# A change to a kernel

A Trainium2 kernel in Tile. Each change is traced through the code before it is run; then its result is given, and at the end why.

## The inputs

From the reference program:

~~~python
D_MODEL = 1024
BATCH = 1
SEQ = 512
DEPTH = 2
DA_HEADS = 4
DA_QK_DIM = 64
DA_V_DIM = 2 * DA_QK_DIM
RET_HEADS = 4
RET_QK_DIM = 64
RET_V_DIM = 64
RET_CHUNK = 128
SC_WIDTH = 256
SC_GROUPS = 4
CONV_W = 3
D_FF = 2816
REL_BUCKETS = 32
REL_MAX_DIST = 128
ROPE_THETA = 10000.0
Q_BLOCK = 128
EPS = 1e-6
N_BRANCH = 3
DA_QK_W = DA_HEADS * 2 * DA_QK_DIM
DA_V_W = DA_HEADS * DA_V_DIM
RET_QK_W = RET_HEADS * RET_QK_DIM
RET_V_W = RET_HEADS * RET_V_DIM
IN_SPLITS = (DA_QK_W, DA_QK_W, DA_V_W,
             RET_QK_W, RET_QK_W, RET_V_W, RET_V_W,
             SC_WIDTH, SC_WIDTH, SC_WIDTH,
             N_BRANCH * D_MODEL)
IN_WIDTH = 2 * DA_QK_W + DA_V_W + 2 * RET_QK_W + 2 * RET_V_W + 3 * SC_WIDTH + N_BRANCH * D_MODEL
kernel_name = "hybrid_gated_diffattn_retention_shortconv"
_drawn_inputs = setup_inputs
def setup_inputs(seed: int = 0) -> dict:
    key = jax.random.key(seed)
    ks = jax.random.split(key, 24)
    f32 = jnp.float32
    nrm = lambda k, shape, s: jax.random.normal(k, shape, f32) * s
    gain = lambda k, shape: 1.0 + 0.05 * jax.random.normal(k, shape, f32)
    return {
        "x": nrm(ks[0], (BATCH, SEQ, D_MODEL), 1.0),
        "rel_bias": nrm(ks[1], (REL_BUCKETS, DA_HEADS), 0.5),
        "norm_mix_g": gain(ks[2], (DEPTH, D_MODEL)),
        "w_in": nrm(ks[3], (DEPTH, D_MODEL, IN_WIDTH), D_MODEL ** -0.5),
        "b_gate": nrm(ks[4], (DEPTH, N_BRANCH * D_MODEL), 0.02),
        "da_q_norm_g": gain(ks[5], (DEPTH, DA_QK_DIM)),
        "da_k_norm_g": gain(ks[6], (DEPTH, DA_QK_DIM)),
        "da_lambda": nrm(ks[7], (DEPTH, 4, DA_QK_DIM), 0.1),
        "da_subln_g": gain(ks[8], (DEPTH, DA_V_DIM)),
        "ret_norm_g": gain(ks[9], (DEPTH, RET_V_DIM)),
        "sc_conv_w": nrm(ks[10], (DEPTH, CONV_W, SC_WIDTH), CONV_W ** -0.5),
        "sc_conv_b": nrm(ks[11], (DEPTH, SC_WIDTH), 0.02),
        "w_branch_da": nrm(ks[12], (DEPTH, DA_V_W, D_MODEL), DA_V_W ** -0.5),
        "w_branch_ret": nrm(ks[13], (DEPTH, RET_V_W, D_MODEL), RET_V_W ** -0.5),
        "w_branch_sc": nrm(ks[14], (DEPTH, SC_WIDTH, D_MODEL), SC_WIDTH ** -0.5),
        "w_out": nrm(ks[15], (DEPTH, D_MODEL, D_MODEL), 0.5 * D_MODEL ** -0.5),
        "norm_ffn_g": gain(ks[16], (DEPTH, D_MODEL)),
        "w_ffn_in": nrm(ks[17], (DEPTH, D_MODEL, 2 * D_FF), D_MODEL ** -0.5),
        "ffn_conv_w": nrm(ks[18], (DEPTH, CONV_W, D_FF), CONV_W ** -0.5),
        "ffn_conv_b": nrm(ks[19], (DEPTH, D_FF), 0.02),
        "w_ffn_out": nrm(ks[20], (DEPTH, D_FF, D_MODEL), 0.5 * D_FF ** -0.5),
    }
def setup_inputs(seed=0):
    import zlib
    import numpy as np
    out = dict(_drawn_inputs(seed))
    spreads = {}
    factors = {'b_gate': 8.0,
     'da_q_norm_g': 3.538,
     'da_k_norm_g': 3.935,
     'da_subln_g': 3.94,
     'ret_norm_g': 4.405,
     'sc_conv_b': 7.136,
     'ffn_conv_b': 7.273}
    for name, (base, spread) in spreads.items():
        noise = np.random.default_rng([zlib.crc32(name.encode()), seed]).standard_normal(out[name].shape)
        drawn = base * np.exp(spread * noise) if base else spread * noise
        out[name] = __import__('jax').numpy.asarray(drawn.astype(out[name].dtype))
    for name, factor in factors.items():
        out[name] = (out[name] * factor).astype(out[name].dtype)
    return out
~~~

## The kernel

This version passes the check below. Lines that stand in the diff are not repeated here, as marked.

~~~python
import math
from contextlib import ExitStack
import numpy as np
import concourse.bass as bass
import concourse.tile as tile
from concourse import mybir
from concourse.masks import make_identity
# ... lines 8 to 13 stand in the diff
PSUM = bass.MemoryType.PSUM
DRAM = bass.MemoryType.DRAM
P = 128
D = 1024
S = 512
DEPTH = 2
KT = D // P
ST = S // P
H = 4
DFF = 2816
FT = DFF // P
GROUPS = (8, 7, 7)
BUCKETS = 32
# ... lines 27 to 64 stand in the diff
            raw = wp.tile([P, n], F32, tag="raw", name="raw_" + name, padded_shape=[P, D])
            nc.sync.dma_start(raw, src)
            hi = wp.tile([P, n], F32R, tag="hi", name="hi_" + name, padded_shape=[P, D])
            lo = wp.tile([P, n], F32R, tag="lo", name="lo_" + name, padded_shape=[P, D])
            A.copy(hi, raw)
            V.tensor_tensor(lo, raw, hi.bitcast(F32), ALU.subtract)
        return hi, lo
    def mm3(o, a, b, start, stop):
        T.matmul(o, a[0], b[0], start=start, stop=False)
        T.matmul(o, a[0], b[1], start=False, stop=False)
        T.matmul(o, a[1], b[0], start=False, stop=stop)
    def split(src, hi, lo, g=None):
        if g is None:
            A.copy(hi, src)
            V.tensor_tensor(lo, src, hi.bitcast(F32), ALU.subtract)
        else:
            A.activation(hi, src, AF.Copy, scale=g)
            V.scalar_tensor_tensor(lo, src, g, hi.bitcast(F32), ALU.mult, ALU.subtract)
        return hi, lo
    def split2(src, t, g=None):
        n = src.shape[-1]
        return split(src, t[:, 0, :n], t[:, 1, :n], g)
    ident = cp.tile([P, P], F32, name="ident")
# ... lines 88 to 95 stand in the diff
    pars = []
    for l in range(DEPTH):
        p_ = cp.tile([P, NPAR], F32, name=f"par{l}")
        nc.scalar.dma_start(p_, par[l])
# ... lines 100 to 106 stand in the diff
    rb = cp.tile([BUCKETS + 1, H], F32, name="rb")
    V.memset(rb[BUCKETS : BUCKETS + 1], -BIG)
    nc.scalar.dma_start(rb[:BUCKETS], relb)
    cuts = ((0, 512), (512, 640))
    oh = []
    for a, b in cuts:
        t = temp(f"oh{a}", b - a)[: BUCKETS + 1]
        nc.scalar.dma_start(t, onehot[:, a:b])
        oh.append(t)
    bias_t = cp.tile([P, H, S], F32, name="bias_t")
    for h in range(H):
        rbb = temp(f"rbb{h}", P)[: BUCKETS + 1]
        V.tensor_copy(rbb, rb[:, h : h + 1].broadcast_to([BUCKETS + 1, P]))
        skew = dr.tile([P * 640], F32, name=f"skew{h}")
        for (a, b), o in zip(cuts, oh):
            ps = aux(f"psb{h}_{a}")
            T.matmul(ps[:, : b - a], rbb, o, start=True, stop=True)
            line = temp(f"line{h}_{a}", b - a)
            V.tensor_copy(line, ps[:, : b - a])
            nc.scalar.dma_start(skew.rearrange("(p n) -> p n", n=640)[:, a:b], line)
        src = skew[127 : 127 + 639 * P].rearrange("(p n) -> p n", n=639)
        nc.scalar.dma_start(bias_t[:, h], src[:, :S])
# ... lines 129 to 134 stand in the diff
        ss = temp(f"ss{name}")
        for k in range(KT):
            g = pt[:, which + k : which + k + 1]
            hi = cp.tile([P, S], F32R, tag=f"xh{k}", name=f"xh{k}_{name}")
            lo = cp.tile([P, S], F32R, tag=f"xl{k}", name=f"xl{k}_{name}")
            xg.append(split(x[k], hi, lo, g))
            if k == 0:
                A.activation(ss, x[k], AF.Square)
            else:
                sq = temp(f"sq{k}{name}")
                A.activation(sq, x[k], AF.Square)
                V.tensor_tensor(ss, ss, sq, ALU.add)
        ps = aux(f"pss{name}")
        for st in range(ST):
            T.matmul(ps[:, st : st + 1], ss[:, st * P : (st + 1) * P], ones[:, 0:1], start=True, stop=True)
# ... lines 150 to 162 stand in the diff
        for k, xk in enumerate(xg):
            sl = slice(k * P, (k + 1) * P)
            mm3(ps, (w[0][:, sl], w[1][:, sl]), xk, k == 0, k == len(xg) - 1)
    def rms_cols(sq, n, scale, name):
        ms = small(n, f"ms{name}")
        V.tensor_reduce(ms, sq, AX.X, ALU.add)
# ... lines 169 to 175 stand in the diff
        for st in range(ST):
            T.transpose(ps[:, st * P : (st + 1) * P], src(st), ident)
        return ps
    def conv(dst, padt, wcol, bcol):
        A.activation(dst, padt[:, 2 : S + 2], AF.Identity, bias=bcol, scale=wcol(2))
        V.scalar_tensor_tensor(dst, padt[:, 1 : S + 1], wcol(1), dst, ALU.mult, ALU.add)
        V.scalar_tensor_tensor(dst, padt[:, 0:S], wcol(0), dst, ALU.mult, ALU.add)
    def layer(l):
        pt = pars[l]
        L = f"L{l}"
# ... lines 186 to 192 stand in the diff
        A.activation(ls, ls, AF.Exp)
        nlam = sp.tile([P, 1], F32, tag="nlam", name=f"nlam{L}", bufs=2)
        V.tensor_tensor(nlam, ls[:, 1:2], ls[:, 0:1], ALU.subtract)
        V.tensor_scalar(nlam, nlam, -lam_init, None, ALU.add)
        xg, r, rB = norm_x(l, G_MIX, f"m{L}")
        r2 = small(4, f"r2{L}")
        V.tensor_tensor(r2, r, r, ALU.mult)
        V.tensor_scalar(r2, r2, 1.0 / 64, None, ALU.mult)
        rh = small(4, f"rh{L}")
        V.tensor_scalar(rh, r, 0.5, None, ALU.mult)
        rqk = sp.tile([P, ST, 2, 2], F32, tag="rqk", name=f"rqk{L}", bufs=2)
# ... lines 204 to 221 stand in the diff
                            (hi[:, sl], lo[:, sl]),
                            k == 0,
                            k == KT - 1,
# ... lines 225 to 274 stand in the diff
                qs = slice(i * P, (i + 1) * P)
                z = small(2, f"z{nm}")
                e = []
# ... lines 278 to 310 stand in the diff
                po.rearrange("p (g d) -> p g d", d=P),
# ... lines 312 to 447 stand in the diff
            project(y, ps, w)
            V.scalar_tensor_tensor(x[e], ps, 0.5, x[e], ALU.mult, ALU.add)
        xg, r, rB = norm_x(l, G_FFN, f"f{L}")
        f0 = 0
        for grp, width in enumerate(GROUPS):
            act = []
            for fi in range(width):
                f = f0 + fi
                ps = main(f"pg{f}{L}")
                project(xg, ps, weights(wf[l, 2 * f], f"fg{L}{f}"))
                padt = pads[f % 2]
                V.tensor_tensor(padt[:, 2 : S + 2], ps, rB, ALU.mult)
                c = temp(f"c{f}{L}")
                wc = FF_W + 3 * f
                conv(c, padt, lambda t: pt[:, wc + t : wc + t + 1], pt[:, FF_B + f : FF_B + f + 1])
                th = temp(f"fth{f}{L}")
                A.activation(th, c, AF.Tanh, scale=0.5)
                V.scalar_tensor_tensor(c, th, 1.0, c, ALU.add, ALU.mult)
                ps = main(f"pu{f}{L}")
                project(xg, ps, weights(wf[l, 2 * f + 1], f"fu{L}{f}"))
# ... lines 468 to 479 stand in the diff
                ps = main(f"p2{grp}{d}{L}")
                project(act, ps, w)
                V.scalar_tensor_tensor(x[d], ps, 0.5, x[d], ALU.mult, ALU.add)
                if l == DEPTH - 1 and grp == len(GROUPS) - 1:
                    nc.sync.dma_start(out[:, d], x[d])
            f0 += width
    for l in range(DEPTH):
        layer(l)
def _consts():
    f = np.float32
    onehot = np.zeros((BUCKETS + 1, 640), f)
    half = BUCKETS // 2
    for n in range(640):
        dist = 511 - n
        if dist < 0:
            onehot[BUCKETS, n] = -1.0
            continue
        b = dist
        if dist >= half:
            b = half + int(math.log(dist / half) / math.log(MAX_DIST / half) * (BUCKETS - half))
            b = min(b, BUCKETS - 1)
        onehot[b, n] = -1.0
    inv = (f(10000.0) ** (-np.arange(32, dtype=f) / f(32))).astype(f)
    ang = (np.arange(S, dtype=f)[:, None] * inv[None, :]).astype(f).astype(np.float64)
    cs, sn = np.cos(ang), np.sin(ang)
    table = np.stack([np.concatenate([cs, cs], 1), np.concatenate([-sn, sn], 1)], 0).astype(f)
# ... lines 506 to 534 stand in the diff
    a["w2"] = cols(i["w_ffn_out"], KT)
    par = np.zeros((DEPTH, P, NPAR), np.float32)
    par[:, :, G_MIX : G_MIX + 8] = i["norm_mix_g"].reshape(DEPTH, KT, P).transpose(0, 2, 1)
    par[:, :, G_FFN : G_FFN + 8] = i["norm_ffn_g"].reshape(DEPTH, KT, P).transpose(0, 2, 1)
    par[:, :, B_GATE : B_GATE + 24] = i["b_gate"].reshape(DEPTH, 24, P).transpose(0, 2, 1)
    par[:, :, G_Q] = np.concatenate([i["da_q_norm_g"]] * 2, 1)
    par[:, :, G_K] = np.concatenate([i["da_k_norm_g"]] * 2, 1)
    par[:, :, G_SUB] = i["da_subln_g"]
    par[:, :, G_RET] = np.concatenate([i["ret_norm_g"]] * 2, 1)
    par[:, :, SC_W : SC_W + 6] = i["sc_conv_w"].reshape(DEPTH, 3, 2, P).transpose(0, 3, 2, 1).reshape(DEPTH, P, 6)
    par[:, :, SC_B : SC_B + 2] = i["sc_conv_b"].reshape(DEPTH, 2, P).transpose(0, 2, 1)
    par[:, :, FF_W : FF_W + 66] = i["ffn_conv_w"].reshape(DEPTH, 3, FT, P).transpose(0, 3, 2, 1).reshape(DEPTH, P, 66)
    par[:, :, FF_B : FF_B + 22] = i["ffn_conv_b"].reshape(DEPTH, FT, P).transpose(0, 2, 1)
    a["par"] = par
    a["lamp"] = C(i["da_lambda"])
# ... lines 550 to 556 stand in the diff
    arrays = _layout({k: np.asarray(v) for k, v in inputs.items()})
    nc = _bacc.Bacc("TRN2", target_bir_lowering=False, num_devices=1)
    maps, args = {}, []
    for name in _ORDER:
        a = arrays[name]
        maps[f"in_{name}"] = a
        args.append(nc.dram_tensor(f"in_{name}", a.shape, mybir.dt.from_np(a.dtype), kind="ExternalInput").ap())
    args.append(nc.dram_tensor("out_0", (P, KT, S), F32, kind="ExternalOutput").ap())
    with tile.TileContext(nc) as tc:
        trunk(tc, *args)
    r = _run(nc, [maps], core_ids=[0])
    got = r.results[0]["out_0"]
    return np.ascontiguousarray(got.transpose(1, 0, 2).reshape(D, S).T)[None]
~~~

## The check

Each version is built for the chip and then run in the instruction-level simulator with its race detector on. The run must end, and the outputs must be finite and agree with the reference within bounds. A version can fail by a data race, a semaphore race, a deadlock, NaN or inf, wrong values, a read of memory that it has not written, or a refusal by the build. The simulator fills memory that was never written with NaN and refuses most reads of bytes that still belong to an earlier tile. Tile gives a tile its slot at its first write; tiles of one tag take their slots in the order in which the code first writes them, while other ready work may be reordered; a deadlock over slots is found when the kernel is built.

## Change 1, to the kernel above

~~~diff
--- before.py
+++ after.py
@@ -8,6 +8,7 @@
 from concourse._compat import with_exitstack
 F32 = mybir.dt.float32
 F32R = mybir.dt.float32r
+I32 = mybir.dt.int32
 AF = mybir.ActivationFunctionType
 ALU = mybir.AluOpType
 AX = mybir.AxisListType
@@ -27,38 +28,48 @@
 MAX_DIST = 128
 EPS = 1e-6
 BIG = 1.0e30
-NCH = 5
 NTU = 30
+GAP = 4
+RATIO = 1.0
 G_MIX, G_FFN, B_GATE, G_Q, G_K, G_SUB, G_RET = 0, 8, 16, 40, 41, 42, 43
 SC_W, SC_B, FF_W, FF_B, NPAR = 44, 50, 52, 118, 140
 @with_exitstack
-def trunk(ctx, tc, xT, wn, wt, wb, wo, wf, w2, par, lamp, relb, onehot, mask, rope, gtab, out):
+def trunk(ctx, tc, xT, wr, wh, wt, wda, wret, wsc, wo, wf, w2, par, lamp, relb, onehot, mask, rope, gtab, out):
     nc = tc.nc
     V, A, G, T = nc.vector, nc.scalar, nc.gpsimd, nc.tensor
     cp = ctx.enter_context(tc.tile_pool(name="cp", bufs=1))
     wp = ctx.enter_context(tc.tile_pool(name="wp", bufs=3))
     tp = ctx.enter_context(tc.tile_pool(name="tp", bufs=1))
     sp = ctx.enter_context(tc.tile_pool(name="sp", bufs=4))
-    pm = ctx.enter_context(tc.tile_pool(name="pm", bufs=4, space=PSUM))
-    pa = ctx.enter_context(tc.tile_pool(name="pa", bufs=4, space=PSUM))
+    pm = ctx.enter_context(tc.tile_pool(name="pm", bufs=8, space=PSUM))
     dr = ctx.enter_context(tc.tile_pool(name="dr", bufs=1, space=DRAM))
     def temp(name, w=S):
         return tp.tile([P, w], F32, tag="s", name=name, bufs=7, padded_shape=[P, S])
     def gslot(name):
-        return tp.tile([P, S], F32, tag="g", name=name, bufs=6)
-    def pair(tag, bufs):
-        def make(name, w=S):
-            return tp.tile([P, 2, w], F32R, tag=tag, name=name, bufs=bufs, padded_shape=[P, 2, S])
-        return make
-    pairN, pairO, pairA = pair("N", 4), pair("om", 8), pair("aT", 2)
-    def quad(name):
-        return tp.tile([P, 4, S], F32R, tag="Q", name=name, bufs=2)
+        return tp.tile([P, S], F32, tag="g", name=name, bufs=10)
+    def pairN(name):
+        return tp.tile([P, 2, S], F32R, tag="N", name=name, bufs=15)
+    def pairA(name, w=S):
+        return tp.tile([P, 2, w], F32R, tag="aT", name=name, bufs=2, padded_shape=[P, 2, S])
+    def wide(name, dt=F32R):
+        return tp.tile([P, ST, 256], dt, tag="N", name=name, bufs=15)
+    def run(steps):
+        for _ in steps:
+            pass
+    def weave(first, second, n):
+        due = 0.0
+        for _ in first:
+            due += n
+            while due >= 1.0:
+                next(second, None)
+                due -= 1.0
+        run(second)
     def small(n, name):
         return sp.tile([P, n], F32, tag=f"s{n}", name=name)
     def main(name):
-        return pm.tile([P, S], F32, tag="main", name=name)
+        return pm.tile([P, S], F32, tag="ps", name=name)
     def aux(name):
-        return pa.tile([P, S], F32, tag="aux", name=name)
+        return pm.tile([P, S], F32, tag="ps", name=name)
     def weights(src, name):
         n = src.shape[1]
         with tc.high_priority():
@@ -88,8 +99,6 @@
     make_identity(nc, ident)
     ones = cp.tile([P, P], F32, name="ones")
     G.memset(ones, 1.0)
-    mhalf = cp.tile([P, 8], F32, name="mhalf")
-    G.memset(mhalf, -0.5)
     x = [cp.tile([P, S], F32, name=f"x{k}") for k in range(KT)]
     for k in range(KT):
         nc.scalar.dma_start(x[k], xT[:, k])
@@ -100,7 +109,7 @@
         pars.append(p_)
     rope_t = cp.tile([P, 2, ST, 64], F32, name="rope_t")
     nc.scalar.dma_start(rope_t, rope)
-    gtab_t = cp.tile([P, 4, ST, 2], F32, name="gtab_t")
+    gtab_t = cp.tile([P, ST, 8], F32, name="gtab_t")
     nc.scalar.dma_start(gtab_t, gtab)
     mask_t = cp.tile([P, P], F32, name="mask_t")
     nc.scalar.dma_start(mask_t, mask)
@@ -129,6 +138,14 @@
     pads = [cp.tile([P, S + 2], F32, name=f"pad{i}") for i in range(2)]
     for t in pads:
         G.memset(t[:, 0:2], 0.0)
+    def rsqrt(f, v, n, name):
+        t = small(n, f"nt{name}")
+        V.tensor_scalar(t.bitcast(I32), v.bitcast(I32), 1, None, ALU.logical_shift_right)
+        V.tensor_scalar(f.bitcast(I32), t.bitcast(I32), -1.0, float(0x5F3759DF), ALU.mult, ALU.add)
+        for _ in range(3):
+            V.scalar_tensor_tensor(t, f, -0.5, f, ALU.mult, ALU.mult)
+            V.tensor_tensor(t, t, v, ALU.mult)
+            V.scalar_tensor_tensor(f, t, 1.5, f, ALU.add, ALU.mult)
     def norm_x(l, which, name):
         pt = pars[l]
         xg = []
@@ -150,13 +167,13 @@
         ms = small(4, f"ms{name}")
         V.tensor_scalar(ms, ps[:, 0:4], 1.0 / D, EPS, ALU.mult, ALU.add)
         r = sp.tile([P, 4], F32, tag="r", name=f"r{name}", bufs=2)
-        G.tensor_tensor(r, ms, mhalf[:, 0:4], ALU.pow)
+        rsqrt(r, ms, 4, name)
         diag = temp(f"diag{name}")
         for st in range(ST):
             V.tensor_scalar(diag[:, st * P : (st + 1) * P], ident, r[:, st : st + 1], None, ALU.mult)
         pr = aux(f"pr{name}")
         T.matmul(pr, ones, diag, start=True, stop=True)
-        rB = sp.tile([P, S], F32, tag="rB", name=f"rB{name}", bufs=2)
+        rB = sp.tile([P, S], F32, tag="rB", name=f"rB{name}", bufs=1)
         A.copy(rB, pr)
         return xg, r, rB
     def project(xg, ps, w):
@@ -169,7 +186,7 @@
         s = scale if isinstance(scale, float) else scale
         V.tensor_scalar(ms, ms, s, EPS, ALU.mult, ALU.add)
         f = small(n, f"f{name}")
-        G.tensor_tensor(f, ms, mhalf[:, 0:n], ALU.pow)
+        rsqrt(f, ms, n, name)
         return f
     def transposes(src, name):
         ps = aux(name)
@@ -186,7 +203,7 @@
         lam_init = 0.8 - 0.6 * math.exp(-0.3 * l)
         lpt = temp(f"lam{L}", 256).rearrange("p (a d) -> p a d", d=64)
         nc.scalar.dma_start(lpt, lamp[l].partition_broadcast(P))
-        lp = small(128, f"lp{L}").rearrange("p (a d) -> p a d", a=2)
+        lp = temp(f"lp{L}", 128).rearrange("p (a d) -> p a d", a=2)
         V.tensor_tensor(lp, lpt[:, 0::2], lpt[:, 1::2], ALU.mult)
         ls = small(2, f"ls{L}")
         V.tensor_reduce(ls, lp, AX.X, ALU.add)
@@ -204,18 +221,17 @@
         rb_ = r.unsqueeze(2).broadcast_to([P, ST, 2])
         V.tensor_scalar(rqk[:, :, 0], rb_, -0.125, None, ALU.mult)
         V.tensor_scalar(rqk[:, :, 1], rb_, 1.0, None, ALU.mult)
-        rret = sp.tile([P, 4, ST, 2], F32, tag="rret", name=f"rret{L}", bufs=2)
-        for c in range(4):
-            V.tensor_tensor(rret[:, c], gtab_t[:, c], rb_, ALU.mult)
-        def natural(c, evacuate):
-            ps = [main(f"pn{c}{st}{L}") for st in range(ST)]
+        rret = sp.tile([P, ST, 8], F32, tag="rret", name=f"rret{L}", bufs=2)
+        V.tensor_tensor(rret, gtab_t, r.unsqueeze(2).broadcast_to([P, ST, 8]), ALU.mult)
+        def natural(src, w, name, evacuate):
+            ps = [main(f"pn{name}{st}")[:, :w] for st in range(ST)]
             for u in range(4):
-                hi, lo = weights(wn[l, c, u], f"n{L}{c}{u}")
+                hi, lo = weights(src[u], f"n{name}{u}")
                 for st in range(ST):
                     cols = slice(st * P, (st + 1) * P)
                     for j in range(2):
                         k = 2 * u + j
-                        sl = slice(j * S, (j + 1) * S)
+                        sl = slice(j * w, (j + 1) * w)
                         mm3(
                             ps[st],
                             (xg[k][0][:, cols], xg[k][1][:, cols]),
@@ -225,50 +241,64 @@
                         )
                     if u == 3:
                         evacuate(st, ps[st])
-        ret = []
+                yield
+        rr = []
+        g8 = lambda t: t.rearrange("p (g d) -> p g d", d=64)
+        def evacuate_rqk(st, ps):
+            pre = temp(f"pre{st}{L}")
+            V.tensor_tensor(g8(pre), g8(ps), rret[:, st].unsqueeze(2).broadcast_to([P, 8, 64]), ALU.mult)
+            t = gslot(f"rr{st}{L}")
+            tb = temp(f"tb{st}{L}")
+            cs = rope_t[:, 0, st].unsqueeze(1).broadcast_to([P, 8, 64])
+            sn = rope_t[:, 1, st].unsqueeze(1).broadcast_to([P, 8, 64])
+            V.tensor_tensor(g8(t), g8(pre), cs, ALU.mult)
+            V.tensor_tensor(g8(tb)[:, :, 0:32], g8(pre)[:, :, 32:64], sn[:, :, 0:32], ALU.mult)
+            V.tensor_tensor(g8(tb)[:, :, 32:64], g8(pre)[:, :, 0:32], sn[:, :, 32:64], ALU.mult)
+            V.tensor_tensor(t, t, tb, ALU.add)
+            rr.append(t)
+        run(natural(wr[l, 0], S, f"rqk{L}", evacuate_rqk))
+        rv = (wide(f"rvh{L}"), wide(f"rvl{L}"))
+        sg = wide(f"sg{L}", F32)
+        def evacuate_rvg(st, ps):
+            A.activation(sg[:, st], ps[:, 256:512], AF.Tanh, scale=rh[:, st : st + 1])
+            split(ps[:, 0:256], rv[0][:, st], rv[1][:, st], r[:, st : st + 1])
+            V.scalar_tensor_tensor(sg[:, st], sg[:, st], 1.0, ps[:, 256:512], ALU.add, ALU.mult)
+        run(natural(wr[l, 1], S, f"rvg{L}", evacuate_rvg))
+        qkv = [None] * H
         def head_chunk(h):
-            nat = tp.tile([P, ST, 256], F32, tag="N", name=f"nat{h}{L}", bufs=4)
+            nat = wide(f"nat{h}{L}", F32)
             v = pairN(f"v{h}{L}")
-            pre = temp(f"pre{h}{L}")
+            ms = small(16, f"msqk{h}{L}")
             def evacuate(st, ps):
                 nm = f"{h}{st}{L}"
                 sl = slice(st * P, (st + 1) * P)
+                A.copy(nat[:, st], ps[:, 0:256])
                 sq = temp(f"sq{nm}", 256)
                 A.activation(sq, ps[:, 0:256], AF.Square)
-                f = rms_cols(sq.rearrange("p (g d) -> p g d", d=64), 4, r2[:, st : st + 1], f"qk{nm}")
-                V.tensor_tensor(f, f, rqk[:, st].rearrange("p a b -> p (a b)"), ALU.mult)
-                V.tensor_tensor(
-                    nat[:, st].rearrange("p (g d) -> p g d", d=64),
-                    ps[:, 0:256].rearrange("p (g d) -> p g d", d=64),
-                    f.unsqueeze(2).broadcast_to([P, 4, 64]),
-                    ALU.mult,
-                )
                 split(ps[:, 256:384], v[:, 0, sl], v[:, 1, sl], r[:, st : st + 1])
-                V.tensor_tensor(
-                    pre[:, sl].rearrange("p (g d) -> p g d", d=64),
-                    ps[:, 384:512].rearrange("p (g d) -> p g d", d=64),
-                    rret[:, h, st].unsqueeze(2).broadcast_to([P, 2, 64]),
-                    ALU.mult,
-                )
-            natural(h, evacuate)
-            rr = gslot(f"rr{h}{L}")
-            tb = temp(f"tb{h}{L}")
-            v4 = lambda t: t.rearrange("p (s g d) -> p s g d", s=ST, d=64)
-            cs = rope_t[:, 0].unsqueeze(2).broadcast_to([P, ST, 2, 64])
-            sn = rope_t[:, 1].unsqueeze(2).broadcast_to([P, ST, 2, 64])
-            V.tensor_tensor(v4(rr), v4(pre), cs, ALU.mult)
-            V.tensor_tensor(v4(tb)[:, :, :, 0:32], v4(pre)[:, :, :, 32:64], sn[:, :, :, 0:32], ALU.mult)
-            V.tensor_tensor(v4(tb)[:, :, :, 32:64], v4(pre)[:, :, :, 0:32], sn[:, :, :, 32:64], ALU.mult)
-            V.tensor_tensor(rr, rr, tb, ALU.add)
-            ret.append(rr)
-            return nat, v
+                V.tensor_reduce(ms[:, 4 * st : 4 * st + 4], g8(sq), AX.X, ALU.add)
+            qkv[h] = nat, v
+            yield from natural(wh[l, h], 384, f"h{h}{L}", evacuate)
+            m4 = ms.rearrange("p (s g) -> p s g", g=4)
+            V.tensor_tensor(m4, m4, r2.unsqueeze(2).broadcast_to([P, ST, 4]), ALU.mult)
+            V.tensor_scalar(ms, ms, EPS, None, ALU.add)
+            f = small(16, f"fqk{h}{L}")
+            rsqrt(f, ms, 16, f"qk{h}{L}")
+            yield
+            V.tensor_tensor(f, f, rqk.rearrange("p s a b -> p (s a b)"), ALU.mult)
+            n4 = nat.rearrange("p s (g d) -> p (s g) d", d=64)
+            V.tensor_tensor(n4, n4, f.unsqueeze(2).broadcast_to([P, 16, 64]), ALU.mult)
         om = [None] * KT
-        def attention(h, nat, v):
-            qk = quad(f"qk{h}{L}")
+        def attention(h):
+            nat, v = qkv[h]
+            qk = []
             for n, gc in ((0, G_Q), (1, G_K)):
                 ps = transposes(lambda st: nat[:, st, n * P : (n + 1) * P], f"pt{n}{h}{L}")
-                split(ps, qk[:, 2 * n], qk[:, 2 * n + 1], pt[:, gc : gc + 1])
+                qk.append(split2(ps, pairN(f"qk{n}{h}{L}"), pt[:, gc : gc + 1]))
+            q, k = qk
+            yield
             po = aux(f"po{h}{L}")
+            zs = small(4, f"zs{h}{L}")
             for i in range(ST):
                 W = (i + 1) * P
                 nm = f"{h}{i}{L}"
@@ -278,33 +308,37 @@
                 for m in range(2):
                     rows = slice(m * 64, (m + 1) * 64)
                     pS = aux(f"pS{m}{nm}")
-                    mm3(
-                        pS[:, :W],
-                        (qk[rows, 0, qs], qk[rows, 1, qs]),
-                        (qk[rows, 2, :W], qk[rows, 3, :W]),
-                        True,
-                        True,
-                    )
+                    mm3(pS[:, :W], (q[0][rows, qs], q[1][rows, qs]), (k[0][rows, :W], k[1][rows, :W]), True, True)
                     s_ = temp(f"s{m}{nm}", W)
                     mn = small(1, f"mn{m}{nm}")
                     V.tensor_tensor_reduce(s_, pS[:, :W], bias_t[:, h, S - W : S], 1.0, 3.0e38, ALU.add, ALU.min, mn)
                     A.activation(s_, s_, AF.Exp, bias=mn, scale=-1.0, accum_out=z[:, m : m + 1])
                     e.append(s_)
-                V.reciprocal(z, z)
-                V.tensor_tensor(z[:, 1:2], z[:, 1:2], nlam, ALU.mult)
-                V.tensor_scalar(e[1], e[1], z[:, 1:2], None, ALU.mult)
-                V.scalar_tensor_tensor(e[0], e[0], z[:, 0:1], e[1], ALU.mult, ALU.add)
+                yield
+                c = small(2, f"c{nm}")
+                V.reciprocal(c, z)
+                V.tensor_copy(zs[:, i : i + 1], c[:, 0:1])
+                V.scalar_tensor_tensor(c[:, 1:2], c[:, 1:2], nlam, z[:, 0:1], ALU.mult, ALU.mult)
+                V.scalar_tensor_tensor(e[0], e[1], c[:, 1:2], e[0], ALU.mult, ALU.add)
                 pT = aux(f"pT{nm}")
                 for J in range(i + 1):
                     T.transpose(pT[:, J * P : (J + 1) * P], e[0][:, J * P : (J + 1) * P], ident)
                 ah, al = split2(pT[:, :W], pairA(f"aT{nm}"))
+                yield
                 for J in range(i + 1):
                     js = slice(J * P, (J + 1) * P)
                     mm3(po[:, qs], (ah[:, js], al[:, js]), (v[:, 0, js], v[:, 1, js]), J == 0, J == i)
             sq = temp(f"sqo{h}{L}")
             A.activation(sq, po, AF.Square)
-            f = rms_cols(sq.rearrange("p (g d) -> p g d", d=P), 4, 1.0 / P, f"o{h}{L}")
-            V.tensor_scalar(f, f, 1.0 - lam_init, None, ALU.mult)
+            ms = small(4, f"mso{h}{L}")
+            V.tensor_reduce(ms, sq.rearrange("p (g d) -> p g d", d=P), AX.X, ALU.add)
+            V.tensor_tensor(ms, ms, zs, ALU.mult)
+            V.tensor_tensor(ms, ms, zs, ALU.mult)
+            V.tensor_scalar(ms, ms, 1.0 / P, EPS, ALU.mult, ALU.add)
+            f = small(4, f"fo{h}{L}")
+            rsqrt(f, ms, 4, f"o{h}{L}")
+            yield
+            V.scalar_tensor_tensor(f, f, 1.0 - lam_init, zs, ALU.mult, ALU.mult)
             on = temp(f"on{h}{L}")
             V.tensor_tensor(
                 on.rearrange("p (g d) -> p g d", d=P),
@@ -312,136 +346,154 @@
                 f.unsqueeze(2).broadcast_to([P, 4, P]),
                 ALU.mult,
             )
+            yield
             ps = transposes(lambda st: on[:, st * P : (st + 1) * P], f"pto{h}{L}")
-            om[h] = split2(ps, pairO(f"om{h}{L}"), pt[:, G_SUB : G_SUB + 1])
-        c0 = head_chunk(0)
-        c1 = head_chunk(1)
-        attention(0, *c0)
-        c2 = head_chunk(2)
-        attention(1, *c1)
-        c3 = head_chunk(3)
-        attention(2, *c2)
-        rv = quad(f"rv{L}").rearrange("p (a b) s -> p a (b s)", a=2).rearrange("p a (s e) -> p a s e", s=ST)
-        sg = tp.tile([P, ST, 256], F32, tag="N", name=f"sg{L}", bufs=4)
-        def evacuate_ret(st, ps):
-            split(ps[:, 0:256], rv[:, 0, st], rv[:, 1, st], r[:, st : st + 1])
-            A.activation(sg[:, st], ps[:, 256:512], AF.Tanh, scale=rh[:, st : st + 1])
-            V.scalar_tensor_tensor(sg[:, st], sg[:, st], 1.0, ps[:, 256:512], ALU.add, ALU.mult)
-        natural(4, evacuate_ret)
-        attention(3, *c3)
-        for p in range(2):
-            kn = split2(ret[2 + p], pairN(f"kn{p}{L}"))
-            rT = quad(f"rT{p}{L}")
-            for n, c in ((0, p), (1, 2 + p)):
-                ps = transposes(lambda st: ret[c][:, st * P : (st + 1) * P], f"ptr{c}{L}")
-                split(ps, rT[:, 2 * n], rT[:, 2 * n + 1])
-            es = slice(p * P, (p + 1) * P)
-            pR = aux(f"pR{p}{L}")
-            for n in range(1, ST):
-                for m in range(n):
-                    ms_ = slice(m * P, (m + 1) * P)
-                    mm3(
-                        pR[:, (n - 1) * P : n * P],
-                        (kn[0][:, ms_], kn[1][:, ms_]),
-                        (rv[:, 0, m, es], rv[:, 1, m, es]),
-                        m == 0,
-                        m == n - 1,
+            om[h] = split2(ps, pairN(f"om{h}{L}"), pt[:, G_SUB : G_SUB + 1])
+        def retention():
+            kn = (wide(f"knh{L}"), wide(f"knl{L}"))
+            for st in range(ST):
+                split(rr[st][:, 256:512], kn[0][:, st], kn[1][:, st])
+            for p in range(2):
+                rT = []
+                for c in (p, 2 + p):
+                    ps = transposes(lambda st: rr[st][:, c * P : (c + 1) * P], f"ptr{c}{L}")
+                    rT.append(split2(ps, pairN(f"rT{c}{L}")))
+                rq, rk = rT
+                yield
+                es = slice(p * P, (p + 1) * P)
+                pR = aux(f"pR{p}{L}")
+                for n in range(1, ST):
+                    for m in range(n):
+                        ms_ = slice(m * P, (m + 1) * P)
+                        mm3(
+                            pR[:, (n - 1) * P : n * P],
+                            (kn[0][:, m, es], kn[1][:, m, es]),
+                            (rv[0][:, m, es], rv[1][:, m, es]),
+                            m == 0,
+                            m == n - 1,
+                        )
+                R = split2(pR[:, : 3 * P], pairA(f"R{p}{L}", 3 * P))
+                yield
+                po = aux(f"por{p}{L}")
+                for hh in range(2):
+                    h = 2 * p + hh
+                    rows = slice(hh * 64, (hh + 1) * 64)
+                    pS = aux(f"pS{h}{L}")
+                    for n in range(ST):
+                        ns = slice(n * P, (n + 1) * P)
+                        mm3(
+                            pS[:, ns],
+                            (rk[0][rows, ns], rk[1][rows, ns]),
+                            (rq[0][rows, ns], rq[1][rows, ns]),
+                            True,
+                            True,
+                        )
+                    d_ = temp(f"rd{h}{L}")
+                    V.tensor_tensor(
+                        d_.rearrange("p (n i) -> p n i", n=ST),
+                        pS.rearrange("p (n i) -> p n i", n=ST),
+                        mask_t.unsqueeze(1).broadcast_to([P, ST, P]),
+                        ALU.mult,
                     )
-            R = split2(pR[:, : 3 * P], pairA(f"R{p}{L}", 3 * P))
-            po = aux(f"por{p}{L}")
-            for hh in range(2):
-                h = 2 * p + hh
-                rows = slice(hh * 64, (hh + 1) * 64)
-                pS = aux(f"pS{h}{L}")
-                for n in range(ST):
-                    ns = slice(n * P, (n + 1) * P)
-                    mm3(
-                        pS[:, ns],
-                        (rT[rows, 2, ns], rT[rows, 3, ns]),
-                        (rT[rows, 0, ns], rT[rows, 1, ns]),
-                        True,
-                        True,
-                    )
-                d_ = temp(f"rd{h}{L}")
+                    PT = split2(d_, pairA(f"PT{h}{L}"))
+                    hs = slice(h * 64, (h + 1) * 64)
+                    yield
+                    for n in range(ST):
+                        ns = slice(n * P, (n + 1) * P)
+                        o = po[:, n * P + hh * 64 : n * P + (hh + 1) * 64]
+                        mm3(o, (PT[0][:, ns], PT[1][:, ns]), (rv[0][:, n, hs], rv[1][:, n, hs]), True, n == 0)
+                        if n:
+                            cs = slice((n - 1) * P + hh * 64, (n - 1) * P + (hh + 1) * 64)
+                            mm3(o, (rq[0][rows, ns], rq[1][rows, ns]), (R[0][rows, cs], R[1][rows, cs]), False, True)
+                pov = po.rearrange("p (g d) -> p g d", d=64)
+                sq = temp(f"sqr{p}{L}")
+                sqv = sq.rearrange("p (g d) -> p g d", d=64)
+                A.activation(sqv, pov, AF.Square)
+                f = rms_cols(sqv, 8, 1.0 / 64, f"r{p}{L}")
+                yield
+                fv = f.rearrange("p (n a) -> p n a", a=2)
+                V.tensor_tensor(fv, fv, rh.unsqueeze(2).broadcast_to([P, ST, 2]), ALU.mult)
+                on = temp(f"onr{p}{L}")
                 V.tensor_tensor(
-                    d_.rearrange("p (n i) -> p n i", n=ST),
-                    pS.rearrange("p (n i) -> p n i", n=ST),
-                    mask_t.unsqueeze(1).broadcast_to([P, ST, P]),
-                    ALU.mult,
+                    on.rearrange("p (g d) -> p g d", d=64), pov, f.unsqueeze(2).broadcast_to([P, 8, 64]), ALU.mult
                 )
-                PT = split2(d_, pairA(f"PT{h}{L}"))
-                hs = slice(h * 64, (h + 1) * 64)
-                for n in range(ST):
-                    ns = slice(n * P, (n + 1) * P)
-                    o = po[:, n * P + hh * 64 : n * P + (hh + 1) * 64]
-                    mm3(o, (PT[0][:, ns], PT[1][:, ns]), (rv[:, 0, n, hs], rv[:, 1, n, hs]), True, n == 0)
-                    if n:
-                        cs = slice((n - 1) * P + hh * 64, (n - 1) * P + (hh + 1) * 64)
-                        mm3(o, (rT[rows, 0, ns], rT[rows, 1, ns]), (R[0][rows, cs], R[1][rows, cs]), False, True)
-            pov = po.rearrange("p (g d) -> p g d", d=64)
-            sq = temp(f"sqr{p}{L}")
-            sqv = sq.rearrange("p (g d) -> p g d", d=64)
-            A.activation(sqv, pov, AF.Square)
-            f = rms_cols(sqv, 8, 1.0 / 64, f"r{p}{L}")
-            fv = f.rearrange("p (n a) -> p n a", a=2)
-            V.tensor_tensor(fv, fv, rh.unsqueeze(2).broadcast_to([P, ST, 2]), ALU.mult)
-            on = temp(f"onr{p}{L}")
-            V.tensor_tensor(
-                on.rearrange("p (g d) -> p g d", d=64), pov, f.unsqueeze(2).broadcast_to([P, 8, 64]), ALU.mult
-            )
-            onv = on.rearrange("p (n e) -> p n e", n=ST)
-            V.tensor_tensor(onv, onv, sg[:, :, es], ALU.mult)
-            ps = transposes(lambda st: on[:, st * P : (st + 1) * P], f"ptor{p}{L}")
-            om[4 + p] = split2(ps, pairO(f"omr{p}{L}"), pt[:, G_RET : G_RET + 1])
+                onv = on.rearrange("p (n e) -> p n e", n=ST)
+                V.tensor_tensor(onv, onv, sg[:, :, es], ALU.mult)
+                yield
+                ps = transposes(lambda st: on[:, st * P : (st + 1) * P], f"ptor{p}{L}")
+                om[4 + p] = split2(ps, pairN(f"omr{p}{L}"), pt[:, G_RET : G_RET + 1])
         def proj_T(u, name):
             w = weights(wt[l, u], f"t{L}{u}")
             ps = main(f"pt{name}")
             project(xg, ps, w)
             return ps
-        for j in range(2):
+        def shortconv(j):
             ev = []
             for b in (1, 2, 0):
-                e = temp(f"sc{b}{j}{L}")
+                if ev:
+                    yield
+                e = gslot(f"sc{b}{j}{L}")
                 V.tensor_tensor(e, proj_T(2 * b + j, f"sc{b}{j}{L}"), rB, ALU.mult)
                 ev.append(e)
             padt = pads[j]
             V.tensor_tensor(padt[:, 2 : S + 2], ev[0], ev[1], ALU.mult)
-            y = temp(f"scy{j}{L}")
+            y = gslot(f"scy{j}{L}")
             wc = SC_W + 3 * j
             conv(y, padt, lambda t: pt[:, wc + t : wc + t + 1], pt[:, SC_B + j : SC_B + j + 1])
             V.tensor_tensor(y, y, ev[2], ALU.mult)
-            om[6 + j] = split2(y, pairO(f"oms{j}{L}"))
+            om[6 + j] = split2(y, pairN(f"oms{j}{L}"))
         bh = small(24, f"bh{L}")
         V.tensor_scalar(bh, pt[:, B_GATE : B_GATE + 24], 0.5, None, ALU.mult)
-        def results(names):
-            out_ = [pairN(n) for n in names[:4]]
-            for n in range(4, len(names), 2):
-                q = quad(names[n])
-                out_ += [q[:, 0:2], q[:, 2:4]]
-            return out_
-        ys = None
+        def gate(b, d):
+            j = b * KT + d
+            t = gslot(f"gt{j}{L}")
+            V.tensor_tensor(t, proj_T(6 + j, f"g{j}{L}"), rB, ALU.mult)
+            A.activation(t, t, AF.Tanh, bias=bh[:, j : j + 1], scale=0.5)
+            return t
+        def branch(t, d, b, w, ks, mats):
+            ps = main(f"pb{d}{b}{L}")
+            for n, k in enumerate(ks):
+                sl = slice(k * P, (k + 1) * P)
+                mm3(ps, (w[0][:, sl], w[1][:, sl]), mats[n], n == 0, n == len(ks) - 1)
+            V.scalar_tensor_tensor(t, t, 1.0, ps, ALU.add, ALU.mult)
+        acc = [None] * KT
+        def side(b, src, mats):
+            for d in range(KT):
+                t = gate(b, d)
+                yield
+                if d % 2 == 0:
+                    w = weights(src[l, d // 2], f"b{b}{L}{d}")
+                branch(t, d, b, w, range(2 * (d % 2), 2 * (d % 2) + 2), mats())
+                if acc[d] is None:
+                    acc[d] = t
+                else:
+                    V.tensor_tensor(acc[d], acc[d], t, ALU.add)
+                yield
+        def chain():
+            yield from retention()
+            for h in range(H):
+                yield from attention(h)
+        def filler():
+            yield from head_chunk(0)
+            for j in range(2):
+                yield from shortconv(j)
+                yield
+            s2 = side(2, wsc, lambda: om[6:8])
+            s1 = side(1, wret, lambda: om[4:6])
+            for h in range(1, H):
+                for _ in range(GAP):
+                    next(s2, None)
+                    yield
+                yield from head_chunk(h)
+            yield from s2
+            yield from s1
+        weave(chain(), filler(), RATIO)
         y = []
         for d in range(KT):
-            gates = []
-            for b in range(3):
-                j = b * KT + d
-                t = gslot(f"gt{j}{L}")
-                V.tensor_tensor(t, proj_T(6 + j, f"g{j}{L}"), rB, ALU.mult)
-                A.activation(t, t, AF.Tanh, bias=bh[:, j : j + 1], scale=0.5)
-                gates.append(t)
-            w = weights(wb[l, d], f"b{L}{d}")
-            if d % 2 == 0 and d >= 4:
-                yq = quad(f"y{d}{L}")
-            yt = pairN(f"y{d}{L}") if d < 4 else yq[:, 2 * (d % 2) : 2 * (d % 2) + 2]
-            for b, ks in ((0, range(0, 4)), (1, range(4, 6)), (2, range(6, 8))):
-                ps = main(f"pb{d}{b}{L}")
-                for k in ks:
-                    sl = slice(k * P, (k + 1) * P)
-                    mm3(ps, (w[0][:, sl], w[1][:, sl]), om[k], k == ks[0], k == ks[-1])
-                V.scalar_tensor_tensor(gates[b], gates[b], 1.0, ps, ALU.add, ALU.mult)
-            V.tensor_tensor(gates[0], gates[0], gates[1], ALU.add)
-            V.tensor_tensor(gates[0], gates[0], gates[2], ALU.add)
-            y.append(split2(gates[0], yt))
+            t = gate(0, d)
+            branch(t, d, 0, weights(wda[l, d], f"bd{L}{d}"), range(4), om[0:4])
+            V.tensor_tensor(t, acc[d], t, ALU.add)
+            y.append(split2(t, pairN(f"y{d}{L}")))
         for e in range(KT):
             w = weights(wo[l, e], f"o{L}{e}")
             ps = main(f"po{e}{L}")
@@ -468,12 +520,7 @@
                 u = temp(f"u{f}{L}")
                 V.tensor_tensor(u, ps, rB, ALU.mult)
                 V.tensor_tensor(u, u, c, ALU.mult)
-                if grp == 1:
-                    if fi >= 4 and fi % 2 == 0:
-                        aq = quad(f"act{f}{L}")
-                    at = pairN(f"act{f}{L}") if fi < 4 else aq[:, 2 * (fi % 2) : 2 * (fi % 2) + 2]
-                else:
-                    at = pairO(f"act{f}{L}")
+                at = pairN(f"act{f}{L}")
                 act.append(split2(u, at))
             for d in range(KT):
                 w = weights(w2[l, d, :, f0 * P : (f0 + width) * P], f"w2{L}{grp}{d}")
@@ -506,29 +553,32 @@
     rope = np.ascontiguousarray(table.reshape(2, ST, P, 64).transpose(2, 0, 1, 3))
     mask = (np.arange(P)[None, :] >= np.arange(P)[:, None]).astype(f)
     pos = np.arange(S, dtype=np.float64)
-    gtab = np.zeros((P, 4, ST, 2), f)
+    gtab = np.zeros((P, ST, 4, 2), f)
     for c in range(4):
         for b in range(2):
             g = np.float64(np.log1p(-(2.0 ** (-5.0 - (2 * (c % 2) + b)))))
             col = np.exp(g * pos) if c < 2 else np.exp(-g * pos) / 8.0
-            gtab[:, c, :, b] = col.reshape(ST, P).T
-    return onehot, mask, rope, gtab
+            gtab[:, :, c, b] = col.reshape(ST, P).T
+    return onehot, mask, rope, gtab.reshape(P, ST, 8)
 def _layout(i):
     C = np.ascontiguousarray
     def cols(w, n):
         L, kk, _ = w.shape
         return C(w.reshape(L, kk // P, P, n, P).transpose(0, 3, 2, 1, 4)).reshape(L, n, P, kk)
     w_in = i["w_in"]
-    ret = [w_in[:, :, 1536 + c * P : 1536 + (c + 1) * P] for c in range(4)]
-    nat = []
-    for h in range(H):
-        nat += [w_in[:, :, o + h * P : o + (h + 1) * P] for o in (0, 512, 1024)] + [ret[h]]
-    nat = np.concatenate(nat + [w_in[:, :, 2048:2560]], 2)
+    nat = np.concatenate([w_in[:, :, o + h * P : o + (h + 1) * P] for h in range(H) for o in (0, 512, 1024)], 2)
+    def rows(w, n, width):
+        return C(w.reshape(DEPTH, 4, 2, P, n, width).transpose(0, 4, 1, 3, 2, 5)).reshape(DEPTH, n, 4, P, 2 * width)
+    def two(w):
+        return C(cols(w, KT).reshape(DEPTH, 4, 2, P, 256).transpose(0, 1, 3, 2, 4)).reshape(DEPTH, 4, P, 512)
     a = {}
     a["xT"] = C(i["x"][0].T.reshape(KT, P, S).transpose(1, 0, 2))
-    a["wn"] = C(nat.reshape(DEPTH, 4, 2, P, NCH, S).transpose(0, 4, 1, 3, 2, 5)).reshape(DEPTH, NCH, 4, P, 2 * S)
+    a["wr"] = rows(w_in[:, :, 1536:2560], 2, S)
+    a["wh"] = rows(nat, H, 384)
     a["wt"] = cols(w_in[:, :, 2560:], NTU)
-    a["wb"] = cols(np.concatenate([i["w_branch_da"], i["w_branch_ret"], i["w_branch_sc"]], 1), KT)
+    a["wda"] = cols(i["w_branch_da"], KT)
+    a["wret"] = two(i["w_branch_ret"])
+    a["wsc"] = two(i["w_branch_sc"])
     a["wo"] = cols(i["w_out"], KT)
     wf = i["w_ffn_in"].reshape(DEPTH, KT, P, 2, FT, P).transpose(0, 4, 3, 2, 1, 5)
     a["wf"] = C(wf).reshape(DEPTH, 2 * FT, P, KT * P)
@@ -550,7 +600,7 @@
     a["relb"] = C(i["rel_bias"])
     a["onehot"], a["mask"], a["rope"], a["gtab"] = _consts()
     return a
-_ORDER = ["xT", "wn", "wt", "wb", "wo", "wf", "w2", "par", "lamp", "relb", "onehot", "mask", "rope", "gtab"]
+_ORDER = ["xT", "wr", "wh", "wt", "wda", "wret", "wsc", "wo", "wf", "w2", "par", "lamp", "relb", "onehot", "mask", "rope", "gtab"]
 def kernel(**inputs):
     import concourse.bacc as _bacc
     from concourse.bass_utils import run_bass_kernel_spmd as _run
~~~

### Trace

1. Hunks in order.
   - Constants: `I32`, `GAP = 4` and `RATIO = 1.0` are added. `NCH` goes.
   - Pools: the two PSUM pools become one, tag "ps", 8 buffers. Tag "g" goes from 6 to 10 slots and "N" from 4 to 15. Tags "om" and "Q" go. `weave` and `run` are added.
   - Setup: `mhalf` goes and `gtab_t` becomes `[P, ST, 8]`.
   - `rsqrt` on VectorE replaces the GpSimd `pow`. It takes an extra `small(n)` tile `t`.
   - `rB` drops to one buffer. `lp` moves to tag "s".
   - `natural`, `head_chunk`, `attention`, `retention`, `shortconv` and `side` become generators.
   - `attention` gains `zs`, `ms` and `f` from `small(4)`.
   - The gate and branch work is split into three sides. `act` moves to `pairN`.
   - `_consts`, `_layout` and `_ORDER` repack the weights.

2. Space per partition.
   - cp: 512+512+16384+1120+2048+128+512+16+8192+32768+4112 = 66304 bytes.
   - wp: 9·4096 = 36864.
   - tp: 14336+20480+61440+8192 = 104448.
   - sp: `rB` 2048, r 32, nlam 8, rqk 128, rret 256, s1 16, s2 32, s4 64, s8 128, s16 256, s24 384, total 3352.
   - The sum is 210968, against about 212,800 (the Trainium skill's SBUF page gives about 208 KiB usable). Rounding the small tiles up to 32 bytes adds a few hundred bytes, so the about 1,800 spare bytes cover it. PSUM: 8 one-bank tiles in 8 banks.

3. Does `rsqrt` compute correctly? The shift on `v.bitcast(I32)` is a logical one. The next op computes `-1·t + 0x5F3759DF` with int32 in and out. The VectorE page says arithmetic is fp32 inside, exact only below 2^24, so the seed loses low bits, around 2^-17 relative. Three Newton steps follow: `t = -0.5 f²`, `·v`, then `(t+1.5)·f`. These remove the error. The value is sound.

4. Is `qkv[h]` filled and scaled before `attention(h)`? Count yields.
   - `retention` yields 6 per p, so 12. `attention` yields 1+8+1+1 = 11. Attentions 0 to 3 therefore start at chain steps 13, 24, 35 and 46.
   - Filler: head 0 takes steps 1–5 and scales `nat` at step 6. The shortconvs take 6–11. Then `s2` takes 12–15 and head 1 takes 16–20, scaling at 21. `s2` takes 21–24, head 2 takes 25–29, scaling at 30. `s2` takes 30–33, head 3 takes 34–38, scaling at 39.
   - Each scaling precedes its attention: 6<13, 21<24, 30<35, 39<46. `om[6]` and `om[7]` exist by step 11, before the first side-2 branch at 13. `om[5]` is set at 13, before side 1 at 43.

5. Tag "g", 10 slots: `rr` has four until chain step 7. Shortconv uses up to four per j. Later there are eight `acc` plus one gate, 9 in all. It fits.

6. Tag "N", 15 slots. First trips: `rvh`, `rvl`, `sg`, `knh`, `knl` and two rT make 7. `nat0` and `v0` at step 4 make 9. After step 7, `om[4]` and the new rT bring it to 10, the old rT being dead. In the middle, step 37 has `om` 0,1,4,5,6,7, two qk, `v2`, `nat3` and `v3`, so 11. At the end, four `om` plus eight y make 12. It fits in program order.

7. Tag "aT", 2 slots: R lives through steps 2–5, with one PT at a time beside it. That is two.

8. Tag "s4": `tag=f"s{n}"` with the pool's `bufs=4`. Who holds it? `r2 = small(4, ...)` and `rh = small(4, ...)` are written at layer start. `rh` is last read by `V.tensor_tensor(fv, fv, rh...)` for p=1, at chain step 12, so it is free before attention 0. `r2` is read by `V.tensor_tensor(m4, m4, r2...)` in every `head_chunk`, the last at filler step 38.

9. Attention 0 in layer 0. `zs` is first written by `V.tensor_copy(zs[:, i : i + 1], c[:, 0:1])` at chain step 15. At step 22 the code writes `ms = small(4, f"mso...")`. Then `rsqrt(f, ms, 4, ...)` writes its `t`, and then `f`. When `f` is first written:
   - `r2` is live, since heads 2 and 3 still read it at steps 29 and 38;
   - `zs` is live, since `V.scalar_tensor_tensor(f, f, 1.0 - lam_init, zs, ...)` comes later;
   - `ms` is live, since the loop multiplies `t` by `v`;
   - `t` is live, being the source of this write and rewritten in the loop.
   
   Four slots are held and `f` needs a fifth.

10. Can a slot free up some other way? `ms` and `t` are released only by instructions that need `f`, and so is `zs`. That leaves `r2`, released by head 3's multiply. Could heads 2 and 3 run ahead? Their `main(...)` tiles are tag "ps", and follow in code order `transposes(...)` for `pto0` at step 24, whose first write needs `on`, hence `f`. Head 2's tiles, first written from step 25, queue behind it. In tag "N", `nat2` also queues behind `om[0]`, which needs that transpose. The cycle closes: `f` waits for `r2`, `r2` for head 3, head 3 for `pto0`, and `pto0` for `f`.

11. Did the old code stay within four? Its deepest point was `r2`, `rh`, `ms` and `f`, exactly four, with `pow` needing no scratch tile. The new `t` and `zs` add two, while only `rh` has left.

12. Remaining places. `s16` holds `ms`, t and f, three. `s8` holds three. `s2` holds `z` and `c`. Tag "s" holds about four to five of 7. The weight packing agrees with its readers: `wh` is 2·384 wide, `wr` 2·512, and `wsc`/`wret` rows of 512 are sliced at `2 * (d % 2)`. The factoring of `1/z0` through `zs` is algebraically consistent: `zs²` enters the mean and `zs` the final factor.

13. Weighing: the arithmetic, weave order and the large tags hold. The fifth "s4" tile in the first attention is certain on every schedule and is found while slots are assigned, before anything runs. The forecast is a deadlock over slots.

Verdict before the run: it deadlocks (chance of passing: 4 in 100).

### Result

The version deadlocked.

~~~text
DeadlockException: Deadlock detected!
Tile fo0L0_1727 (needed by I-1730, InstTensorScalarPtr from kernel.py::144) is waiting for a slot of tag 's4' of pool 'sp' (bufs=4); all of that tag's slots are held by mso0L0_1722, nto0L0_1728, r2L0_267, zs0L0_1331.
Tile hi_nh2L02_1941 (needed by I-1943, InstTensorCopy from kernel.py::80) is waiting for a slot of tag 'hi' of pool 'wp' (bufs=3); all of that tag's slots are held by hi_b2L02_1742, hi_nh2L00_1851, hi_nh2L01_1891.
Tile raw_b2L04_2146 (needed by I-2147, InstDMACopy from kernel.py::77) is waiting for a slot of tag 'raw' of pool 'wp' (bufs=3); all of that tag's slots are held by raw_nh2L02_1939, raw_nh2L03_1980, raw_tL026_2087.
If the tiles on a line above must be live at the same time, raise bufs= for their tag or give some of them another tag.
  line 615, in kernel: with tile.TileContext(nc) as tc:
~~~

## Trying a fix

Step 9 found it: `fo0L0` is the fifth `s4` tile, behind `mso0L0`, `nto0L0`, `r2L0` and `zs0L0` with `bufs=4`. The waits on `hi` and `raw` follow from it. Giving the long-lived `r2` its own tag frees one slot for every attention.

~~~diff
--- before.py
+++ after.py
@@ -213,5 +213,5 @@
         V.tensor_scalar(nlam, nlam, -lam_init, None, ALU.add)
         xg, r, rB = norm_x(l, G_MIX, f"m{L}")
-        r2 = small(4, f"r2{L}")
+        r2 = sp.tile([P, 4], F32, tag="r2", name=f"r2{L}", bufs=2)
         V.tensor_tensor(r2, r, r, ALU.mult)
         V.tensor_scalar(r2, r2, 1.0 / 64, None, ALU.mult)
~~~

In attention, `s4` then holds `zs`, `ms`, `t` and `f`, exactly four, and `rh` has gone by chain step 12. The new tag costs 64 bytes padded, inside the spare space. By program order, `N` peaks near 12 of 15, `g` at 9 of 10, `aT` at 2 of 2 and `hi` below 3, so no second slot cycle appears. The values of the integer seed in `rsqrt` remain the main risk. Chance of passing: 86 in 100.

The patched version passed the check.

The run bears out the cause: one separate tag for `r2` lets the build finish and the check pass. It cures the fault, adds no order and gives up only 64 bytes; chip behaviour was not run. "every attention" is too wide: `r2` is last read at step 38, while `f` is first written at 22, 33, 44 and 55, so only attentions 0 and 1 lacked the slot. Moving `zs` instead would also leave four by count, not run.

## Why change 1 failed

The rule that decides comes from the check: Tile gives a tile its slot at its first write, and tiles of one tag are first written in code order. A tag therefore needs as many slots as it has tiles live at once, unless the tiles' last uses can be ordered ahead of the write that waits.

Before the change `pow` needed no scratch tile and there was no `zs`, so four slots were enough.

On a chip. The build stops while the instructions are being ordered, so no program exists and nothing reaches a chip.

The trace in hindsight. Steps 8 and 9 decided it and hold: they counted the four live tiles when `f` is first written. Recounted, the 12 yields in `retention`, the 11 in `attention`, the head scalings at 6, 21, 30 and 39, and the 210968 bytes of SBUF stand.

Step 10 inferred that later heads cannot run ahead to free `r2`. The first result bears the conclusion out, but the message does not show the route through "ps" and "N", which rests on the code order.

The first build stopped too early to test steps 3, 5, 6, 7 and 12. The patched version leaves those lines as they were and passes, so none of them hid a fault that the check finds. Their exact counts are not shown by the pass.

Step 1 says that `attention` gains `ms` and `f` along with `zs`. The old `attention` already took `ms` and `f` from `small(4)` through `rms_cols`, so only `zs` and the `t` of `rsqrt` are new there, as step 11 counts.

To carry over. When a change adds a scratch tile inside a helper or a longer-lived tile through a size-keyed allocator such as `small`, count all live tiles of that tag at the helper's deepest write, including values held for work that comes later in the code, as `r2` was for heads 2 and 3 before the change too.
